# A change to a kernel

A Trainium2 kernel in raw Bass. Each change is traced through the code before it is run; then its result is given, and at the end why.

## The inputs

From the reference program:

~~~python
D_MODEL = 1024
BATCH = 1
SEQ = 256
DEPTH = 2
N_MIXERS = 2
DIFF_HEAD_DIM = 64
DIFF_HEADS = D_MODEL // (2 * DIFF_HEAD_DIM)
MOBA_HEAD_DIM = 64
MOBA_HEADS = D_MODEL // MOBA_HEAD_DIM
MOBA_BLOCK = 256
MOBA_TOPK = 3
Q_BLOCK = 128
MOBA_Q_CHUNK = 16
D_FF = 2816
N_EXPERTS = 8
TOP_K_EXPERTS = 2
D_EXPERT = 3584
NORM_EPS = 1e-6
SUBLN_EPS = 1e-5
N_DIFF_LAYERS = (DEPTH + 1) // 2
N_MOBA_LAYERS = DEPTH // 2
kernel_name = 'hybrid_diffattn_moba_moe_trunk'
_drawn_inputs = setup_inputs
def setup_inputs(seed: int = 0) -> dict:
    key = jax.random.key(seed)
    ks = jax.random.split(key, 18)
    D = D_MODEL
    nrm = jax.random.normal
    return {
        'x': nrm(ks[0], (BATCH, SEQ, D), jnp.float32),
        'norm_mix': 1.0 + 0.02 * nrm(ks[1], (DEPTH, D), jnp.float32),
        'norm_ffn': 1.0 + 0.02 * nrm(ks[2], (DEPTH, D), jnp.float32),
        'diff_w_qkv': nrm(ks[3], (N_DIFF_LAYERS, D, 3 * D), jnp.float32) * D ** -0.5,
        'diff_w_o': nrm(ks[4], (N_DIFF_LAYERS, D, D), jnp.float32) * D ** -0.5,
        'diff_lambda': 0.1 * nrm(ks[5], (N_DIFF_LAYERS, 4, DIFF_HEAD_DIM), jnp.float32),
        'diff_subln': 1.0 + 0.02 * nrm(ks[6], (N_DIFF_LAYERS, 2 * DIFF_HEAD_DIM), jnp.float32),
        'moba_w_qkv': nrm(ks[7], (N_MOBA_LAYERS, D, 3 * D), jnp.float32) * D ** -0.5,
        'moba_w_o': nrm(ks[8], (N_MOBA_LAYERS, D, D), jnp.float32) * D ** -0.5,
        'ffn_w_gate': nrm(ks[9], (N_DIFF_LAYERS, D, D_FF), jnp.float32) * D ** -0.5,
        'ffn_w_up': nrm(ks[10], (N_DIFF_LAYERS, D, D_FF), jnp.float32) * D ** -0.5,
        'ffn_w_down': nrm(ks[11], (N_DIFF_LAYERS, D_FF, D), jnp.float32) * D_FF ** -0.5,
        'moe_router': nrm(ks[12], (N_MOBA_LAYERS, D, N_EXPERTS), jnp.float32) * D ** -0.5,
        'moe_w_gate': nrm(ks[13], (N_MOBA_LAYERS, N_EXPERTS, D, D_EXPERT), jnp.float32) * D ** -0.5,
        'moe_w_up': nrm(ks[14], (N_MOBA_LAYERS, N_EXPERTS, D, D_EXPERT), jnp.float32) * D ** -0.5,
        'moe_w_down': nrm(ks[15], (N_MOBA_LAYERS, N_EXPERTS, D_EXPERT, D), jnp.float32) * D_EXPERT ** -0.5,
        'final_norm': 1.0 + 0.02 * nrm(ks[16], (D,), jnp.float32),
    }
def setup_inputs(seed=0):
    import zlib
    import numpy as np
    out = dict(_drawn_inputs(seed))
    spreads = {}
    factors = {}
    for name, (base, spread) in spreads.items():
        noise = np.random.default_rng([zlib.crc32(name.encode()), seed]).standard_normal(out[name].shape)
        drawn = base * np.exp(spread * noise) if base else spread * noise
        out[name] = __import__('jax').numpy.asarray(drawn.astype(out[name].dtype))
    for name, factor in factors.items():
        out[name] = (out[name] * factor).astype(out[name].dtype)
    return out
~~~

## The kernel

This version passes the check below. Parts that the changes do not touch are left out, as marked.

~~~python
import math
from contextlib import ExitStack
import numpy as np
import concourse.bass as bass
from concourse import mybir
F32 = mybir.dt.float32
F32R = mybir.dt.float32r
I32 = mybir.dt.int32
U32 = mybir.dt.uint32
ALU = mybir.AluOpType
ACT = mybir.ActivationFunctionType
AX = mybir.AxisListType
P = 128
GROUP = 512
RING = 7
HL = 12
AHEAD = 8
# ... lines 18 to 21 left out
def trunk(nc, x, norm_mix, norm_ffn, diff_w_qkv, diff_w_o, diff_lambda, diff_subln, moba_w_qkv, moba_w_o,
          ffn_w_gate, ffn_w_up, ffn_w_down, moe_router, moe_w_gate, moe_w_up, moe_w_down, final_norm, out):
    _, T, D = x.shape
    TB = T // P
    KD = D // P
    FF = ffn_w_gate.shape[2]
    E, DE = moe_w_gate.shape[1], moe_w_gate.shape[3]
    W = 512
    NF = -(-FF // W)
    NE = DE // W
    FBW = W // P
    PAIRS = D // P
    UNITS = PAIRS * TB
# ... lines 35 to 45 left out
    QKV = [("qk", 0), ("v", 0), ("qk", 1), ("qk", 2), ("v", 1), ("qk", 3)]
# ... lines 47 to 51 left out
        for kind, j in QKV:
# ... lines 53 to 100 left out
    MAX_ITEMS = E + 3
# ... lines 102 to 105 left out
    with ExitStack() as ctx:
        def sb(name, shape, dt=F32, stack=ctx):
            return stack.enter_context(nc.sbuf_tensor(name, shape, dt))
        def sem(name):
# ... lines 110 to 121 stand in the diff
        expert_no = sb("expert_no", [P, E])
        xhi = sb("xhi", [P, KD, T], F32R)
        xlo = sb("xlo", [P, KD, T], F32R)
        resT = sb("resT", [P, KD, T])
        rowbuf = sb("rowbuf", [P, TB, D])
        rt = sb("rt", [P, KD, E])
        ident = sb("ident", [P, P])
        ones = sb("ones", [P, P])
        before = sb("before", [P, P])
        slotno = sb("slotno", [P, P])
        gain_rows = sb("gain_rows", [40, P])
        gain_cols = sb("gain_cols", [P, 40])
        small = sb("small", [P, 16])
        ssq = sb("ssq", [P, 2, TB])
        rstd = sb("rstd", [P, 2, TB])
# ... lines 137 to 165 left out
        hid = hidT[:, 0:2, :].rearrange("p b n -> p (b n)")
        hhi = sb("hhi", [P, FBW, T], F32R)
        hlo = sb("hlo", [P, FBW, T], F32R)
        ihi = sb("ihi", [P, KD, P], F32R)
# ... lines 170 to 182 stand in the diff
        logitT = sb("logitT", [2 * E, T])
        count = pickT[:, :].rearrange("p (a t) -> p a t", a=2)
        chosen = sb("chosen", [P, 2, TB, E])
        member = sb("member", [P, TB, E], F32R)
        pos = sb("pos", [P, 3, E])
        over = sb("over", [P, 5 + E])
        over2 = sb("over2", [P, 2 + E])
        over4 = sb("over4", [P, 4 + E])
# ... lines 191 to 206 stand in the diff
        minus_one = sb("minus_one", [P, TB])
        euler = sb("euler", [P, TB])
# ... lines 209 to 211 left out
        psA = ctx.enter_context(nc.psum_tensor("psA", [P, 2, W], F32))
        psB = ctx.enter_context(nc.psum_tensor("psB", [P, 2, W], F32))
# ... lines 214 to 220 stand in the diff
        lam_in = sem("lam_in")
        gain_in = sem("gain_in")
# ... lines 223 to 229 left out
        scales_set = sem("scales_set")
# ... lines 231 to 236 left out
        sq_done = sem("sq_done")
        sq_added = sem("sq_added")
        norm_mm = sem("norm_mm")
        norm_eps = sem("norm_eps")
        norm_set = sem("norm_set")
# ... lines 242 to 274 left out
        block_added = sem("block_added")
        thi_done = sem("thi_done")
# ... lines 277 to 291 stand in the diff
        gather_mm = sem("gather_mm")
# ... lines 293 to 295 left out
        scratch_set = sem("scratch_set")
        pairs_set = sem("pairs_set")
        pairs_out = sem("pairs_out")
        table_in = sem("table_in")
# ... lines 300 to 305 stand in the diff
        pickT_set = sem("pickT_set")
# ... lines 307 to 310 left out
        m_silu = sem("m_silu")
        m_hid = sem("m_hid")
# ... lines 313 to 319 left out
        block = ctx.enter_context(nc.Block())
# ... lines 321 to 330 stand in the diff
            return t[:, :, :].rearrange("p b n -> p (b n)")[:, 0:w * TB]
# ... lines 332 to 339 left out
        def f(ap):
            return ap.bitcast(F32)
# ... lines 342 to 349 left out
        def part_of(t, s, g, size=1):
            slot = t[s % RING]
# ... lines 352 to 380 left out
        GAIN_ROW = (0, 2 * KD, KD, 3 * KD)
        NORM_OF = {0: 0, 2: 1, 3: 2}
        ADDED = {2: 0, 3: 4}
        PARTS = [(half, tb) for half in range(2) for tb in range(TB)]
        def turned(b, q):
            if b == 0:
                return psY[:, q, :]
            return psA[:, q, :] if q < 2 else psY[:, q - 2, :]
        def raw_block(b, q):
# ... lines 390 to 404 stand in the diff
                sp.dma_start(rowbuf[:, tb, :], x[0, tb * P:(tb + 1) * P, :]).then_inc(x_in[tb], 16)
            for s, (src, groups) in enumerate(slots):
# ... lines 407 to 411 left out
                dst = ring[s % RING][:, 0:groups * GROUP]
                if s in paired:
                    dst = dst.rearrange("p (k a n) -> p k a n", a=2, n=T)
                    first = 0
                    if s == 0:
# ... lines 417 to 420 left out
                        first = 6
                    for a in range(2):
                        sp.dma_start(dst[:, first:, a, :], src[:, first:, a, :]).then_inc(slot_full[s % RING], 16)
                else:
                    dst = dst.rearrange("p (k n) -> p k n", n=src.shape[2])
# ... lines 426 to 432 left out
            def item(i, e):
                for j, (kind, c) in enumerate(item_slots):
                    r = (NS + j) % RING
                    if kind == "down":
                        src = moe_w_down[0][e, c * W:(c + 1) * W, :].rearrange("(g p) n -> p g n", p=P)
                    else:
                        w = moe_w_gate if kind == "gate" else moe_w_up
                        src = w[0][e, :, c * W:(c + 1) * W].rearrange("(k p) n -> p k n", p=P)
# ... lines 441 to 460 left out
        def _(act):
# ... lines 462 to 556 left out
            for layer in range(2):
# ... lines 558 to 568 left out
                for t in range(STEPS):
# ... lines 570 to 589 left out
                    for s in ends[layer][t]:
                        kind, j = QKV[s - s0]
# ... lines 592 to 630 left out
            nc.scalar.copy(rt_parts[:, :, 0:E], rt[:, :, :]).then_inc(rt_split, 1)
            nc.scalar.copy(ident_r[:, :], ident[:, :])
            nc.scalar.copy(count[:, 0, :], ones[:, :])
            nc.scalar.copy(count[:, 1, :], before[:, :]).then_inc(count_set, 1)
            def item_split(i, first, last):
                for m in range(first, last, 2):
                    j, g = m // GS, m % GS
                    if g == 0:
# ... lines 639 to 649 stand in the diff
                act.wait_ge(m_hidT, i * NE + (c + 1))
                nc.scalar.copy(hhi[:, :, place_of(c)], psB[:, 1, :].rearrange("p (b t) -> p b t", t=P)).then_inc(m_hhi, 1)
            def raw_hi(first, n):
# ... lines 653 to 666 stand in the diff
                act.wait_ge(block_added, 2 * q + 2)
# ... lines 668 to 675 left out
                raw_hi(k, 1)
# ... lines 677 to 697 stand in the diff
                act.wait_ge(gate_set, i + 1)
                act.wait_ge(y_stored, 16 * (i + 1))
                act.wait_ge(group_used, used_at(i, 0))
                nc.scalar.activation(out_row(0), psY[:, 0:2, :].rearrange("p b n -> p (b n)"), ACT.Copy,
                                     scale=gate_of_slot[:, 0:1]).then_inc(y_out, 1)
                done = AHEAD + 2
                for c in range(NE):
                    stop = GS * (item_slot["gate", c] + 1) + AHEAD
                    item_split(i, done, stop)
# ... lines 707 to 721 stand in the diff
                act.wait_ge(group_used, used_at(n, 4 * half - 4))
                nc.scalar.activation(yhi[:, half * W:(half + 1) * W], psY[:, half, :], ACT.Copy,
                                     scale=gate_of_slot[:, 0:1]).then_inc(yhi_done, 1)
            act.dma_start(gain, final_norm.partition_broadcast(P)).then_inc(gain_in, 16)
            for part, (half, tb) in enumerate(PARTS):
                act.wait_ge(add_done, part + 1)
# ... lines 728 to 731 left out
            for tb in range(TB):
                act.wait_ge(out_gained, tb + 1)
                part = out_row(tb)[:, 0:W]
                nc.scalar.activation(part, part, ACT.Copy, scale=rstd[:, 1, tb:tb + 1]).then_inc(out_first, 1)
        @block.gpsimd
        def _(pool):
            links = [0]
            def link(ins):
                links[0] += 1
                ins.then_inc(chain_pool, 1)
                pool.wait_ge(chain_pool, links[0])
# ... lines 743 to 767 left out
            nc.gpsimd.tensor_tensor(q_scale[:, 1, :], q_scale[:, 1, :], repeat(second_head[:, 0], 1, PAIRS),
                                    ALU.mult).then_inc(scales_set, 1)
            def root(norm, at):
                pool.wait_ge(norm_eps, norm + 1)
                nc.gpsimd.tensor_tensor(at, at, halfneg[:, 0:TB], ALU.pow).then_inc(norm_set, 1)
# ... lines 773 to 779 left out
                root(norm, rstd_all[:, T:T + TB])
# ... lines 781 to 787 stand in the diff
            nc.gpsimd.iota(pairs[:, :, :, 0], pattern=[[0, 2], [P, TB]], base=0, channel_multiplier=1,
# ... lines 789 to 791 left out
            pool.dma_start(x_rows[T:T + 1, :], f(yhi[0:1, :])).then_inc(scratch_set, 16)
            pool.dma_start(table_of.rearrange("(p b) c -> p (b c)", p=P),
                           table[:, :, :].rearrange("p b c -> p (b c)")).then_inc(scratch_set, 16)
            nc.gpsimd.memset(over[:, 0:5], 0.0)
            nc.gpsimd.memset(over2[:, 0:2], 0.0)
            nc.gpsimd.memset(over4[:, 0:4], 0.0)
# ... lines 798 to 805 stand in the diff
            link(tt(over4[:, 4:4 + E], over2[:, 2:2 + E], over2[:, 0:E], ALU.add))
# ... lines 807 to 815 stand in the diff
            link(tt(hit[:, :, :], hit[:, :, :], repeat(over[:, 5:5 + E], 1, 3), ALU.mult))
            link(tt(hit[:, :, :], hit[:, :, :], repeat(expert_no[:, :], 1, 3), ALU.mult))
            for w in (4, 2):
                link(tt(hit[:, :, 0:w], hit[:, :, 0:w], hit[:, :, w:2 * w], ALU.add))
            link(tt(extra_f[:, 1:4], hit[:, :, 0], hit[:, :, 1], ALU.add))
# ... lines 821 to 848 stand in the diff
                                                 pairs[:, a, tb, :], None).then_inc(pairs_out, 16)
            pool.wait_ge(pairs_out, 16 * 4)
            pool.dma_start(table[:, :, :], table_of.rearrange("(b p) c -> p b c", p=P)).then_inc(table_in, 16)
            pool.wait_ge(table_in, 16)
            n = n_items(pool)
            with pool.Fori(0, n) as i:
                pool.wait_ge(y_out, i + 1)
                nc.gpsimd.tensor_copy(gate_of_slot[:, :], table[:, bass.ds(i + 1, 1), 1]).then_inc(gate_set, 1)
                pool.wait_ge(gather_mm, 2 * i + 2)
                nc.gpsimd.tensor_copy(token_of[:, :], table[:, bass.ds(i + 2, 1), 0]).then_inc(token_set, 1)
                pool.wait_ge(table_in, 16)
# ... lines 860 to 865 stand in the diff
            link(tt(last_token[:, 1:2], last_token[:, 1:2], minus_block[:, :], ALU.add))
            for tb in range(TB):
                nc.gpsimd.tensor_scalar(pickT[:, tb * P:(tb + 1) * P], slotno[:, :], last_token[:, tb:tb + 1], None,
                                        ALU.is_equal).then_inc(pickT_set, 1)
            for a in range(2):
                if a:
                    pool.wait_ge(back_in, 16 * TB)
                for tb in range(TB):
                    nc.gpsimd.indirect_dma_start(rowbuf[:, tb, :], None, out_rows_of[:, :],
                                                 bass.IndirectOffsetOnAxis(row_of[:, a, tb:tb + 1], 0),
                                                 compute_op=ALU.add).then_inc(back_in, 16)
# ... lines 877 to 883 left out
        def _(dve):
            links = [0]
            def link(ins):
                links[0] += 1
                ins.then_inc(chain_dve, 1)
                dve.wait_ge(chain_dve, links[0])
# ... lines 890 to 899 left out
            def normed_lo(b, q):
                dve.wait_ge(xhi_done, 4 * b + q + 1)
                for a in range(2):
                    k, col = 2 * q + a, GAIN_ROW[NORM_OF[b]] + 2 * q + a
# ... lines 904 to 907 left out
            def heads_lo(b, first, last):
                for q in range(first, last):
                    bank = turned(b, q)
# ... lines 911 to 921 left out
            def add_squares(norm, q, part):
                dve.wait_ge(sq_done, 4 * norm + q + 1)
                if q >= 2:
                    dve.wait_ge(sq_added, 4 * norm + q - 1)
                nc.vector.tensor_tensor(sq_first, sq_first, part, ALU.add).then_inc(sq_added, 1)
            def sum_squares(norm):
                for q in range(1, KD // 2):
                    add_squares(norm, q, sq_next if norm else raw_sq[q])
                dve.wait_ge(sq_added, 4 * norm + 3)
                nc.vector.tensor_tensor(sq_next[:, 0:T], sq_first[:, 0:T], sq_first[:, T:2 * T], ALU.add).then_inc(sq_added, 1)
            def norm_column(norm):
                dve.wait_ge(norm_mm, norm + 1)
# ... lines 934 to 940 stand in the diff
                for tb in range(TB):
                    ins = nc.vector.tensor_scalar(hidT[:, 3, tb * P:(tb + 1) * P], ident[:, :],
                                                  rstd_all[:, T + tb:T + tb + 1], None, ALU.mult)
# ... lines 944 to 947 left out
            def copy_qk(layer, idx):
# ... lines 949 to 953 left out
                for a in range(2):
                    pair = 2 * j + a
# ... lines 956 to 991 left out
            def output_rows(layer, u):
                pair, tb = u // TB, u % TB
# ... lines 994 to 1131 left out
            def item_halve(i, first, last, step=4):
                for m in range(first, last, step):
                    j, g = m // GS, m % GS
                    dve.wait_ge(hi_done, used_at(i, m + step))
                    nc.vector.tensor_tensor(item_part(wlo, j, g, step), item_part(ring, j, g, step),
                                            f(hi_of(NG + m, step)), ALU.subtract).then_inc(lo_done, step)
            def raw_lo(first, n):
# ... lines 1139 to 1156 stand in the diff
            dve.wait_ge(block_done, 2)
            add_block(psB[:, 0, :], 2, block_added, 2)
# ... lines 1159 to 1161 left out
            for a in range(2):
                r = resT[:, 6 + a, :]
                nc.vector.tensor_tensor(r, psB[:, 1, a * T:(a + 1) * T], r, ALU.add).then_inc(block_added, 1)
# ... lines 1165 to 1229 stand in the diff
                    item_halve(i, done, stop, 4 if c else 2)
                    if c:
                        hidden_lo(i, c - 1)
                    done, stop = stop, GS * (item_slot["up", c] + 1) + AHEAD
# ... lines 1234 to 1247 stand in the diff
                nc.vector.scalar_tensor_tensor(out=ylo[:, ws], in0=psY[:, half, :], scalar=gate_of_slot[:, 0:1],
                                               in1=f(yhi[:, ws]), op0=ALU.mult, op1=ALU.subtract).then_inc(ylo_done, 1)
            dve.wait_ge(back_in, 16 * 2 * TB)
            for part, (half, tb) in enumerate(PARTS):
                dve.wait_ge(scatter_mm, part + 1)
                ps, r = psA[:, half, :] if tb else psY[:, 2 + half, :], rowbuf[:, tb, half * W:(half + 1) * W]
                nc.vector.tensor_tensor(r, ps, r, ALU.add).then_inc(add_done, 1)
# ... lines 1255 to 1264 left out
        def _(pe):
            mm = nc.tensor.matmul
# ... lines 1267 to 1403 left out
            def keep_clock(n, bank=None):
                for _ in range(n):
                    nc.tensor.transpose((psB[:, 1, :] if bank is None else bank)[:, 0:P], ident[:, :], ident[:, :])
# ... lines 1407 to 1485 left out
            for fb in range(4):
# ... lines 1487 to 1490 left out
                if fb == 3:
# ... lines 1492 to 1498 stand in the diff
                for k in range(first, last):
                    pe.wait_ge(tlo_done, k + 1)
                    for which in (0, 1):
                        ins = mm(psA[0:2 * E, 0, 0:T], rt_parts[:, k, :], T_part(which, k, 1),
                                 start=k == 0 and which == 0, stop=k == KD - 1 and which == 1)
# ... lines 1504 to 1546 stand in the diff
                    ins = nc.tensor.transpose(slot_bank(q)[:, (k % 4) * P:(k % 4 + 1) * P], slot_rows[:, k * P:(k + 1) * P],
                                              ident[:, :])
                ins.then_inc(gather_mm, 1)
            def hidden_turn(i, c):
                pe.wait_ge(m_hid, i * NE + (c + 1))
# ... lines 1552 to 1554 left out
            def item_slot_products(i, j):
                kind, c = item_slots[j]
# ... lines 1557 to 1562 left out
                for g in range(GS):
# ... lines 1564 to 1575 left out
                    if kind == "down":
                        half, k = divmod(g, FBW) if j == IS - 1 else (g % 2, g // 2)
                        ins = three(psY[:, half, :], hhi[:, k, place_of(c)], hlo[:, k, place_of(c)], wh, wl,
                                    c == 0 and k == 0, c == NE - 1 and k == FBW - 1)
                    else:
                        ps = (psA if kind == "gate" else psB)[:, 0, :]
# ... lines 1582 to 1594 stand in the diff
                    item_slot_products(i, j)
                    if kind == "gate" and c:
# ... lines 1597 to 1621 left out
~~~

## The check

Each version is built for the chip and then run in the instruction-level simulator with its race detector on. The run must end, and the outputs must be finite and agree with the reference within bounds. A version can fail by a data race, a semaphore race, a deadlock, NaN or inf, wrong values, a read of memory that it has not written, or a refusal by the build. The simulator fills memory that was never written with NaN and refuses most reads of bytes that still belong to an earlier tile.

## Change 1, to the kernel above

~~~diff
--- before.py
+++ after.py
@@ -110,12 +110,11 @@
             return ctx.enter_context(nc.semaphore(name))
         ring, wlo = [], []
         for slot in range(RING):
-            if slot == 3:
-                whi = sb("whi", [P, HL, GROUP], F32R)
             raw = ExitStack()
             ring.append(sb(f"ring{slot}", [P, SLOT], F32, raw))
             raw.close()
             wlo.append(sb(f"wlo{slot}", [P, SLOT], F32R))
+        whi = sb("whi", [P, HL, GROUP], F32R)
         items = ExitStack()
         slot_rows = sb("slot_rows", [P, D], F32, items)
         items.close()
@@ -170,13 +169,14 @@
         ilo = sb("ilo", [P, KD, P], F32R)
         yhi = sb("yhi", [P, D], F32R)
         ylo = sb("ylo", [P, D], F32R)
-        pick = sb("pick", [P, TB, P], F32R)
+        pick = sb("pick", [P, TB, P])
         pickT = sb("pickT", [P, T], F32R)
-        eqA = sb("eqA", [P, TB, P])
+        sum_parts = sb("sum_parts", [2 * E, E])
+        first = sb("first", [P, TB])
+        rs_of_slot = sb("rs_of_slot", [P, 1])
         ident_r = sb("ident_r", [P, P], F32R)
         gate_of_slot = sb("gate_of_slot", [P, 1])
         rt_parts = sb("rt_parts", [P, KD, 2 * E], F32R)
-        logit = sb("logit", [P, TB, E])
         top = sb("top", [P, TB, E])
         top_at = sb("top_at", [P, TB, E], U32)
         top_atf = sb("top_atf", [P, TB, E])
@@ -191,16 +191,14 @@
         over_before = sb("over_before", [P, E])
         far = sb("far", [P, TB, E])
         jump = sb("jump", [P, E])
-        key_jump = sb("key_jump", [P, 2, TB])
         jump_base = sb("jump_base", [P, E])
         first_place = sb("first_place", [P, E])
         place = sb("place", [P, TB, E])
         taken = sb("taken", [P, 2, TB, E])
         hit = sb("hit", [P, 3, E])
-        key = sb("key", [P, 2, TB])
-        pairs = sb("pairs", [P, 2, TB, 2])
+        pairs = sb("pairs", [P, 2, TB, 3])
         row_of = sb("row_of", [P, 2, TB], U32)
-        table = sb("table", [P, MAX_ITEMS + 2, 2])
+        table = sb("table", [P, MAX_ITEMS + 2, 3])
         token_of = sb("token_of", [P, 1], U32)
         last_token = sb("last_token", [P, TB])
         minus_block = sb("minus_block", [P, 1])
@@ -214,7 +212,7 @@
         psY = ctx.enter_context(nc.psum_tensor("psY", [P, 4, W], F32))
         x_rows = nc.dram_tensor("x_rows", [T + 1, D], F32, kind="Internal").ap()
         out_rows_of = nc.dram_tensor("out_rows_of", [(MAX_ITEMS + 1) * P, D], F32, kind="Internal").ap()
-        table_of = nc.dram_tensor("table_of", [(MAX_ITEMS + 2) * P, 2], F32, kind="Internal").ap()
+        table_of = nc.dram_tensor("table_of", [(MAX_ITEMS + 2) * P, 3], F32, kind="Internal").ap()
         x_in = [sem(f"x_in{tb}") for tb in range(TB)]
         head_in = [sem(f"head_in{j}") for j in range(3)]
         gains_in = sem("gains_in")
@@ -277,15 +275,13 @@
         tlo_done = sem("tlo_done")
         rowT_mm = sem("rowT_mm")
         rows_set = sem("rows_set")
+        rows_next = sem("rows_next")
         logit_mm = sem("logit_mm")
         logitT_out = sem("logitT_out")
         count_set = sem("count_set")
-        rowhi_done = sem("rowhi_done")
-        rowlo_done = sem("rowlo_done")
-        logit_half = sem("logit_half")
         member_set = sem("member_set")
         pos_mm = sem("pos_mm")
-        place_set = sem("place_set")
+        first_set = sem("first_set")
         pos_set = sem("pos_set")
         table_set = sem("table_set")
         pick_set = sem("pick_set")
@@ -300,6 +296,7 @@
         token_set = sem("token_set")
         slot_rows_in = sem("slot_rows_in")
         gate_set = sem("gate_set")
+        rs_set = sem("rs_set")
         y_out = sem("y_out")
         y_stored = sem("y_stored")
         back_in = sem("back_in")
@@ -321,10 +318,6 @@
         def repeat(ap, dim, n):
             layout = [list(d) for d in ap.ap]
             return bass.AP(ap.tensor, ap.offset, layout[:dim] + [[0, n]] + layout[dim:])
-        def half_rows(t, half):
-            return t[:, :, :].rearrange("p k t -> p (k t)").rearrange("p (b h n) -> p b h n", b=TB, n=W)[:, :, half, :]
-        def row_parts(t, tb):
-            return t[:, :, :].rearrange("p k t -> p (k t)")[:, tb * D:(tb + 1) * D]
         def place_of(c):
             return slice(c % 2 * P, c % 2 * P + P)
         def flat(t, w):
@@ -390,15 +383,15 @@
             return psY[:, q, :] if b == 0 else blocks(resT, 2 * q, 2)
         def four(ps):
             return ps[:, :, :].rearrange("p b (a t) -> p (b a) t", t=T)
-        def half_of(t, half):
-            return t[:, :, half * W:(half + 1) * W]
-        def half_of_bank(half):
-            return psY[:, 2 - 2 * half:4 - 2 * half, :]
+        def row_bank(half, tb):
+            return psY[:, tb, :] if half == 0 else (psY[:, 2, :], psB[:, 1, :])[tb]
         sq_first, sq_next = blocks(hidT, 0, 2), blocks(hidT, 2, 2)
         raw_sq = (sq_first, sq_next, rowbuf[:, 1, 0:W], rowbuf[:, 1, W:D])
-        SUMMED = 4 * 3 + 2
+        SUMMED = 4 * 3 + 3
         def slot_bank(q):
             return psY[:, 2 + q, :]
+        def first_bank(q):
+            return psA[:, 1, :] if q == 0 else slot_bank(q)
         @block.sync
         def _(sp):
             for tb in range(TB):
@@ -639,11 +632,11 @@
                         act.wait_ge(slot_full[(NS + j) % RING], slot_landed(i, j))
                     act.wait_ge(group_used, used_at(i, m + 2 - HL))
                     nc.scalar.copy(hi_of(NG + m, 2), item_part(ring, j, g, 2)).then_inc(hi_done, 2)
-            def gather_hi(i, q):
+            def gather_hi(i, q, bank):
                 act.wait_ge(gather_mm, 2 * i + (q + 1))
                 for a in range(4):
                     col = GAIN_ROW[3] + 4 * q + a
-                    ins = nc.scalar.activation(ihi[:, 4 * q + a, :], slot_bank(q)[:, a * P:(a + 1) * P], ACT.Copy,
+                    ins = nc.scalar.activation(ihi[:, 4 * q + a, :], bank[:, a * P:(a + 1) * P], ACT.Copy,
                                                scale=gain_cols[:, col:col + 1])
                 ins.then_inc(ihi_done, 1)
             def hidden_hi(i, c):
@@ -653,14 +646,6 @@
                 nc.scalar.copy(T_part(0, first, n), blocks(resT, first, n)).then_inc(thi_done, n)
             def raw_square(q):
                 nc.scalar.activation(raw_sq[q], blocks(resT, 2 * q, 2), ACT.Square, scale=D ** -0.5).then_inc(sq_done, 1)
-            def rows_out(half):
-                act.wait_ge(rowT_mm, 2 * half + 2)
-                nc.scalar.copy(half_of(rowbuf, half), half_of_bank(half)).then_inc(rows_set, 1)
-            def rows_hi(half):
-                act.wait_ge(rows_set, half + 1)
-                for tb in range(TB):
-                    nc.scalar.activation(half_rows(xhi, half)[:, tb, :], rowbuf[:, tb, half * W:(half + 1) * W],
-                                         ACT.Copy, scale=rstd[:, 0, tb:tb + 1]).then_inc(rowhi_done, 1)
             split_to(NG)
             item_split(0, 0, AHEAD - 2)
             for q in range(2):
@@ -677,21 +662,20 @@
             raw_square(3)
             act.wait_ge(logit_mm, 1)
             nc.scalar.copy(logitT[:, :], psA[0:2 * E, 0, 0:T]).then_inc(logitT_out, 1)
+            act.wait_ge(rowT_mm, TB)
+            act.wait_ge(sq_added, SUMMED - 1)
+            nc.scalar.copy(rowbuf[:, :, 0:W], psY[:, 0:TB, :]).then_inc(rows_set, 1)
+            nc.scalar.activation(small[:, 8:9], ones[:, 0:1], ACT.Silu)
+            act.wait_ge(pos_mm, 2)
+            nc.scalar.copy(pos[:, TB, :], psB[:, 0, 0:E]).then_inc(pos_set, 1)
+            act.wait_ge(first_set, 1)
+            nc.scalar.copy(pos[:, 0:TB, :], psA[:, 0, 0:TB * E].rearrange("p (b e) -> p b e", e=E)).then_inc(pos_set, 1)
             item_split(0, AHEAD - 2, AHEAD)
-            act.wait_ge(sq_added, SUMMED)
-            rows_out(0)
             act.wait_ge(zero_set, 1)
             act.dma_start(out_rows_of[E * P:(MAX_ITEMS + 1) * P, :].rearrange("(b p) n -> p b n", p=P),
                           repeat(f(yhi[:, :]), 1, MAX_ITEMS + 1 - E)).then_inc(y_stored, 16)
-            nc.scalar.activation(small[:, 8:9], ones[:, 0:1], ACT.Silu)
-            act.wait_ge(norm_set, 4)
-            rows_hi(0)
-            act.wait_ge(place_set, 1)
-            nc.scalar.copy(pos[:, :, :], psA[:, 0, 0:3 * E].rearrange("p (b e) -> p b e", e=E)).then_inc(pos_set, 1)
-            rows_out(1)
-            rows_hi(1)
             for q in range(2):
-                gather_hi(0, q)
+                gather_hi(0, q, first_bank(q))
             n = n_items(act)
             with act.Fori(0, n) as i:
                 item_split(i, AHEAD, AHEAD + 2)
@@ -707,15 +691,17 @@
                     done = stop
                     if c:
                         hidden_hi(i, c - 1)
+                    if c == 0:
+                        act.wait_ge(rs_set, i + 1)
                     act.wait_ge(group_used, used_at(i, stop - AHEAD))
-                    nc.scalar.activation(hid, psA[:, 0, :], ACT.Silu).then_inc(m_silu, 1)
+                    nc.scalar.activation(hid, psA[:, 0, :], ACT.Silu, scale=rs_of_slot[:, 0:1]).then_inc(m_silu, 1)
                 stop = LAST_TURN + AHEAD
                 item_split(i, done, stop)
                 hidden_hi(i, NE - 1)
-                gather_hi(i + 1, 0)
+                gather_hi(i + 1, 0, slot_bank(0))
                 item_split(i, stop, IG)
                 item_split(i + 1, 0, AHEAD // 2)
-                gather_hi(i + 1, 1)
+                gather_hi(i + 1, 1, slot_bank(1))
                 item_split(i + 1, AHEAD // 2, AHEAD)
             act.wait_ge(gate_set, n + 1)
             for half in range(2):
@@ -781,7 +767,7 @@
             pool.wait_ge(turn_done, 12)
             nc.gpsimd.memset(gate_of_slot[:, :], 0.0).then_inc(gate_set, 1)
             nc.gpsimd.memset(table[:, :, 0], float(T))
-            nc.gpsimd.memset(table[:, :, 1], 0.0)
+            nc.gpsimd.memset(table[:, :, 1:3], 0.0)
             nc.gpsimd.memset(minus_block[:, :], -float(P))
             nc.gpsimd.memset(minus_one[:, :], -1.0)
             nc.gpsimd.memset(euler[:, :], math.e)
@@ -798,8 +784,11 @@
             nc.gpsimd.tensor_scalar(first_place[:, :], expert_no[:, :], float(P), None, ALU.mult)
             nc.gpsimd.tensor_scalar(jump_base[:, :], expert_no[:, :], -float(P), float(P * (E - 1)), ALU.mult,
                                     ALU.add).then_inc(scales_set, 1)
+            tt = nc.gpsimd.tensor_tensor
+            tt(sum_parts[:, :], ident[0:2 * E, 0:E], ident[0:2 * E, E:2 * E], ALU.add).then_inc(scales_set, 1)
+            pool.wait_ge(sq_done, 4 * 3 + 2)
+            tt(raw_sq[0], raw_sq[0], raw_sq[1], ALU.add).then_inc(sq_added, 1)
             root(3, rstd[:, 0, :])
-            tt = nc.gpsimd.tensor_tensor
             pool.wait_ge(pos_set, 1)
             link(nc.gpsimd.tensor_scalar(over[:, 5:5 + E], pos[:, 2, :], float(P), None, ALU.is_gt))
             link(tt(over2[:, 2:2 + E], over[:, 4:4 + E], over[:, 3:3 + E], ALU.add))
@@ -807,9 +796,10 @@
             link(tt(over_before[:, :], over4[:, 4:4 + E], over4[:, 0:E], ALU.add))
             link(tt(extra_f[:, 0:1], over_before[:, E - 1:E], over[:, 4 + E:5 + E], ALU.add))
             nc.gpsimd.tensor_copy(extra[:, 0:1], extra_f[:, 0:1]).then_inc(table_set, 1)
-            pool.wait_ge(rowhi_done, 2 * TB)
+            pool.wait_ge(rows_set, 1)
+            pool.wait_ge(rows_next, 1)
             for tb in range(TB):
-                pool.dma_start(x_rows[tb * P:(tb + 1) * P, :], f(row_parts(xhi, tb))).then_inc(scratch_set, 16)
+                pool.dma_start(x_rows[tb * P:(tb + 1) * P, :], rowbuf[:, tb, :]).then_inc(scratch_set, 16)
             for s in range(3):
                 ins = nc.gpsimd.tensor_scalar(hit[:, s, :], over_before[:, :], float(s), None, ALU.is_equal)
             link(ins)
@@ -821,28 +811,26 @@
             nc.gpsimd.tensor_copy(extra[:, 1:4], extra_f[:, 1:4]).then_inc(table_set, 1)
             link(nc.gpsimd.tensor_scalar(jump[:, :], over_before[:, :], float(P), None, ALU.mult))
             link(tt(jump[:, :], jump[:, :], jump_base[:, :], ALU.add))
+            pool.wait_ge(pos_set, 2)
             link(nc.gpsimd.tensor_scalar(far[:, :, :], pos[:, 0:TB, :], float(P), None, ALU.is_ge))
             link(tt(far[:, :, :], far[:, :, :], repeat(jump[:, :], 1, TB), ALU.mult))
-            pool.wait_ge(pick_set, 2)
-            link(tt(taken[:, :, :, :], chosen[:, :, :, :], repeat(far[:, :, :], 1, 2), ALU.mult))
+            link(tt(place[:, :, :], pos[:, 0:TB, :], repeat(first_place[:, :], 1, TB), ALU.add))
+            link(tt(place[:, :, :], place[:, :, :], far[:, :, :], ALU.add))
+            link(tt(taken[:, :, :, :], chosen[:, :, :, :], repeat(place[:, :, :], 1, 2), ALU.mult))
             for w in (4, 2, 1):
                 link(tt(taken[:, :, :, 0:w], taken[:, :, :, 0:w], taken[:, :, :, w:2 * w], ALU.add))
-            link(tt(key_jump[:, :, :], key[:, :, :], taken[:, :, :, 0], ALU.add))
-            link(nc.gpsimd.tensor_scalar(key_jump[:, :, :], key_jump[:, :, :], float(P), None, ALU.add))
-            link(nc.gpsimd.tensor_copy(row_of[:, :, :], key_jump[:, :, :]))
+            link(nc.gpsimd.tensor_scalar(taken[:, :, :, 0], taken[:, :, :, 0], float(P), None, ALU.add))
+            link(nc.gpsimd.tensor_copy(row_of[:, :, :], taken[:, :, :, 0]))
+            for a in range(2):
+                nc.gpsimd.tensor_copy(pairs[:, a, :, 2], rstd[:, 0, :])
             link(tt(wtmp[:, 0, :], top[:, :, 1], top[:, :, 0], ALU.subtract))
             link(tt(wtmp[:, 0, :], wtmp[:, 0, :], rstd[:, 0, :], ALU.mult))
             link(tt(wtmp[:, 0, :], euler[:, :], wtmp[:, 0, :], ALU.pow))
             link(nc.gpsimd.tensor_scalar(wtmp[:, 1, :], wtmp[:, 0, :], 1.0, None, ALU.add))
             link(tt(pairs[:, 0, :, 1], wtmp[:, 1, :], minus_one[:, :], ALU.pow))
             tt(pairs[:, 1, :, 1], pairs[:, 0, :, 1], wtmp[:, 0, :], ALU.mult).then_inc(pairs_set, 1)
-            pool.wait_ge(rowlo_done, 2)
+            pool.wait_ge(pairs_set, 1)
             pool.wait_ge(scratch_set, 16 * 4)
-            for tb in range(TB):
-                pool.dma_start(x_rows[tb * P:(tb + 1) * P, :], f(row_parts(xlo, tb)),
-                               accum_op=ALU.add).then_inc(scratch_set, 16)
-            pool.wait_ge(pairs_set, 1)
-            pool.wait_ge(scratch_set, 16 * 6)
             for a in range(2):
                 for tb in range(TB):
                     nc.gpsimd.indirect_dma_start(table_of[:, :], bass.IndirectOffsetOnAxis(row_of[:, a, tb:tb + 1], 0),
@@ -860,6 +848,8 @@
                 pool.wait_ge(token_set, i + 1)
                 nc.gpsimd.indirect_dma_start(slot_rows[:, :], None, x_rows[:, :],
                                              bass.IndirectOffsetOnAxis(token_of[:, 0:1], 0)).then_inc(slot_rows_in, 16)
+                pool.wait_ge(m_hid, i * NE + NE)
+                nc.gpsimd.tensor_copy(rs_of_slot[:, :], table[:, bass.ds(i + 2, 1), 2]).then_inc(rs_set, 1)
             nc.gpsimd.tensor_copy(last_token[:, 0:1], table[:, bass.ds(n, 1), 0])
             link(nc.gpsimd.tensor_copy(last_token[:, 1:2], table[:, bass.ds(n, 1), 0]))
             pool.wait_ge(y_stored, 16 * (n + 1))
@@ -934,7 +924,7 @@
                 if norm < 3:
                     dst, src = rstd_all[:, T:T + TB], psY[:, 3, T:T + TB]
                 else:
-                    dst, src = rstd[:, 0, :], psB[:, 0, 0:TB * 64].rearrange("p (b n) -> p b n", n=64)[:, :, 0]
+                    dst, src = rstd[:, 0, :], psY[:, 3, 0:TB * 64].rearrange("p (b n) -> p b n", n=64)[:, :, 0]
                 nc.vector.tensor_scalar(dst, src, EPS, None, ALU.add).then_inc(norm_eps, 1)
             def norm_diagonals(norm):
                 dve.wait_ge(norm_set, norm + 1)
@@ -1139,18 +1129,11 @@
                 dve.wait_ge(thi_done, first + n)
                 nc.vector.tensor_tensor(T_part(1, first, n), blocks(resT, first, n), f(T_part(0, first, n)),
                                         ALU.subtract).then_inc(tlo_done, n)
-            def rows_lo(half):
-                for tb in range(TB):
-                    dve.wait_ge(rowhi_done, TB * half + (tb + 1))
-                    ins = nc.vector.scalar_tensor_tensor(
-                        out=half_rows(xlo, half)[:, tb, :], in0=rowbuf[:, tb, half * W:(half + 1) * W],
-                        scalar=rstd[:, 0, tb:tb + 1], in1=f(half_rows(xhi, half)[:, tb, :]), op0=ALU.mult, op1=ALU.subtract)
-                ins.then_inc(rowlo_done, 1)
             halve_to(NG)
             dve.wait_ge(rt_split, 1)
             nc.vector.tensor_tensor(rt_parts[:, :, E:2 * E], rt[:, :, :], f(rt_parts[:, :, 0:E]),
                                     ALU.subtract).then_inc(rt_split, 1)
-            item_halve(0, 0, AHEAD // 2, 2)
+            item_halve(0, 0, AHEAD - 2, 2)
             dve.wait_ge(block_done, 1)
             for q in range(2):
                 add_block(psA[:, q, :], q, block_added, 2)
@@ -1165,65 +1148,55 @@
             raw_lo(4, 2)
             for a in range(2):
                 raw_lo(6 + a, 1)
-            for q in range(2):
-                dve.wait_ge(sq_done, 4 * 3 + 2 * q + 2)
-                if q:
-                    dve.wait_ge(sq_added, SUMMED - 1)
-                nc.vector.tensor_tensor(raw_sq[q], raw_sq[2 * q], raw_sq[2 * q + 1], ALU.add).then_inc(sq_added, 1)
+            dve.wait_ge(sq_done, 4 * 3 + 4)
+            dve.wait_ge(sq_added, SUMMED - 2)
+            nc.vector.tensor_tensor(raw_sq[1], raw_sq[2], raw_sq[3], ALU.add).then_inc(sq_added, 1)
+            dve.wait_ge(sq_added, SUMMED - 1)
+            nc.vector.tensor_tensor(raw_sq[0], raw_sq[0], raw_sq[1], ALU.add).then_inc(sq_added, 1)
             dve.wait_ge(logit_mm, 2)
-            pair = psA[:, 1, 0:2 * TB * E].rearrange("p (b h e) -> p b h e", h=2, e=E)
-            nc.vector.tensor_copy(logit[:, :, :], pair[:, :, 0, :]).then_inc(logit_half, 1)
-            dve.wait_ge(logit_half, 1)
-            link(nc.vector.tensor_tensor(logit[:, :, :], pair[:, :, 1, :], logit[:, :, :], ALU.add))
             for tb in range(TB):
-                ins = nc.vector.max(top[:, tb, :], logit[:, tb, :])
+                ins = nc.vector.max(top[:, tb, :], psA[:, 1, tb * E:(tb + 1) * E])
             link(ins)
             for tb in range(TB):
-                ins = nc.vector.max_index(top_at[:, tb, :], top[:, tb, :], logit[:, tb, :])
+                ins = nc.vector.max_index(top_at[:, tb, :], top[:, tb, :], psA[:, 1, tb * E:(tb + 1) * E])
             link(ins)
             link(nc.vector.tensor_copy(top_atf[:, :, :], top_at[:, :, :]))
             link(nc.vector.tensor_tensor(chosen[:, :, :, :], repeat(repeat(expert_no[:, :], 1, TB), 1, 2),
                                          repeat(top_atf[:, :, 0:2].rearrange("p b a -> p a b"), 3, E), ALU.is_equal))
             nc.vector.tensor_tensor(member[:, :, :], chosen[:, 0, :, :], chosen[:, 1, :, :], ALU.add).then_inc(member_set, 1)
             norm_column(3)
-            dve.wait_ge(scales_set, 2)
+            dve.wait_ge(member_set, 1)
             dve.wait_ge(pos_mm, 1)
-            nc.vector.tensor_tensor(place[:, :, :], psA[:, 0, 0:TB * E].rearrange("p (b e) -> p b e", e=E),
-                                    repeat(first_place[:, :], 1, TB), ALU.add).then_inc(place_set, 1)
-            dve.wait_ge(place_set, 1)
-            link(nc.vector.tensor_tensor(taken[:, :, :, :], chosen[:, :, :, :], repeat(place[:, :, :], 1, 2), ALU.mult))
-            link(nc.vector.tensor_reduce(out=key[:, :, :], in_=taken[:, :, :, :], axis=AX.X, op=ALU.add))
-            def first_one_hots():
-                for tb in range(TB):
-                    ins = nc.vector.tensor_scalar(eqA[:, tb, :], slotno[:, :], key[:, 0, tb:tb + 1], None, ALU.is_equal)
-                ins.then_inc(pick_set, 1)
-            def one_hots():
-                dve.wait_ge(pick_set, 1)
-                for tb in range(TB):
-                    ins = nc.vector.scalar_tensor_tensor(
-                        out=pick[:, tb, :], in0=slotno[:, :], scalar=key[:, 1, tb:tb + 1], in1=eqA[:, tb, :],
-                        op0=ALU.is_equal, op1=ALU.add)
-                ins.then_inc(pick_set, 1)
-            def gather_lo(i, q):
+            nc.vector.scalar_tensor_tensor(
+                out=first[:, :], in0=psA[:, 0, 0:TB * E].rearrange("p (b e) -> p b e", e=E)[:, :, 0], scalar=1.0,
+                in1=f(member[:, :, 0]), op0=ALU.add, op1=ALU.mult).then_inc(first_set, 1)
+            dve.wait_ge(first_set, 1)
+            for tb in range(TB):
+                nc.vector.tensor_scalar(pick[:, tb, :], slotno[:, :], first[:, tb:tb + 1], -1.0, ALU.subtract,
+                                        ALU.is_equal).then_inc(pick_set, 1)
+            dve.wait_ge(sq_added, SUMMED)
+            for tb in range(TB):
+                dve.wait_ge(rowT_mm, TB + tb + 1)
+                ins = nc.vector.tensor_copy(rowbuf[:, tb, W:D], row_bank(1, tb))
+            ins.then_inc(rows_next, 1)
+            def gather_lo(i, q, bank):
                 dve.wait_ge(ihi_done, 2 * i + (q + 1))
                 for a in range(4):
                     k, col = 4 * q + a, GAIN_ROW[3] + 4 * q + a
                     nc.vector.scalar_tensor_tensor(
-                        out=ilo[:, k, :], in0=slot_bank(q)[:, a * P:(a + 1) * P], scalar=gain_cols[:, col:col + 1],
+                        out=ilo[:, k, :], in0=bank[:, a * P:(a + 1) * P], scalar=gain_cols[:, col:col + 1],
                         in1=f(ihi[:, k, :]), op0=ALU.mult, op1=ALU.subtract).then_inc(ilo_done, 1)
             def hidden_lo(i, c):
                 dve.wait_ge(m_hhi, i * NE + (c + 1))
                 nc.vector.tensor_tensor(hlo[:, :, place_of(c)], psB[:, 1, :].rearrange("p (b t) -> p b t", t=P),
                                         f(hhi[:, :, place_of(c)]), ALU.subtract).then_inc(m_hlo, 1)
-            first_one_hots()
-            one_hots()
-            rows_lo(0)
-            rows_lo(1)
-            gather_lo(0, 0)
+            dve.wait_ge(norm_mm, 5)
+            nc.vector.tensor_copy(rs_of_slot[:, :], psB[:, 0, T:T + 1]).then_inc(rs_set, 1)
+            gather_lo(0, 0, first_bank(0))
             n = n_items(dve)
             with dve.Fori(0, n) as i:
-                gather_lo(i, 1)
-                item_halve(i, AHEAD // 2, AHEAD, 2)
+                gather_lo(i, 1, slot_bank(1))
+                item_halve(i, AHEAD - 2, AHEAD, 2)
                 done = AHEAD
                 for c in range(NE):
                     stop = GS * (item_slot["gate", c] + 1) + AHEAD
@@ -1234,14 +1207,18 @@
                     item_halve(i, done, stop)
                     done = stop
                     dve.wait_ge(m_silu, i * NE + (c + 1))
+                    if c == 0:
+                        dve.wait_ge(rs_set, i + 1)
                     dve.wait_ge(group_used, used_at(i, stop - AHEAD))
-                    nc.vector.tensor_tensor(hid, psB[:, 0, :], hid, ALU.mult).then_inc(m_hid, 1)
+                    nc.vector.scalar_tensor_tensor(out=hid, in0=psB[:, 0, :], scalar=rs_of_slot[:, 0:1], in1=hid,
+                                                   op0=ALU.mult, op1=ALU.mult).then_inc(m_hid, 1)
                 stop = LAST_TURN + AHEAD
                 item_halve(i, done, stop)
                 hidden_lo(i, NE - 1)
-                gather_lo(i + 1, 0)
+                gather_lo(i + 1, 0, slot_bank(0))
                 item_halve(i, stop, IG)
                 item_halve(i + 1, 0, AHEAD // 2)
+                item_halve(i + 1, AHEAD // 2, AHEAD - 2, 2)
             for half in range(2):
                 ws = slice(half * W, (half + 1) * W)
                 dve.wait_ge(yhi_done, half + 1)
@@ -1492,7 +1469,7 @@
                     ins.then_inc(group_used, 5)
             def turn_rows(half, tb):
                 for k in range(4 * half, 4 * half + 4):
-                    ins = nc.tensor.transpose(half_of_bank(half)[:, tb, k % 4 * P:(k % 4 + 1) * P],
+                    ins = nc.tensor.transpose(row_bank(half, tb)[:, k % 4 * P:(k % 4 + 1) * P],
                                               resT[:, k, tb * P:(tb + 1) * P], ident[:, :])
                 ins.then_inc(rowT_mm, 1)
             def logits(first, last):
@@ -1504,43 +1481,37 @@
                 return ins
             pe.wait_ge(rt_split, 2)
             logits(0, 4)
-            keep_clock(4, psA[:, 1, :])
+            turn_rows(0, 0)
             logits(4, KD).then_inc(logit_mm, 1)
-            for tb in range(TB):
-                turn_rows(0, tb)
+            turn_rows(0, 1)
+            pe.wait_ge(scales_set, 3)
             pe.wait_ge(logitT_out, 1)
             for tb in range(TB):
-                ins = nc.tensor.transpose(psA[:, 1, 2 * tb * E:2 * (tb + 1) * E], logitT[:, tb * P:(tb + 1) * P],
-                                          ident[0:2 * E, 0:2 * E])
+                ins = mm(psA[:, 1, tb * E:(tb + 1) * E], logitT[:, tb * P:(tb + 1) * P], sum_parts[:, :], start=True, stop=True)
             ins.then_inc(logit_mm, 1)
+            for tb in range(TB):
+                turn_rows(1, tb)
             pe.wait_ge(sq_added, SUMMED)
-            for q in range(2):
-                for tb in range(TB):
-                    for a in range(2):
-                        ins = mm(psB[:, 0, tb * 64:(tb + 1) * 64], raw_sq[q][:, a * T + tb * P:a * T + (tb + 1) * P], ones[:, 0:64],
-                                 start=q == 0 and tb == 0 and a == 0, stop=q == 1 and a == 1, skip_group_check=True)
+            for tb in range(TB):
+                for a in range(2):
+                    ins = mm(psY[:, 3, tb * 64:(tb + 1) * 64], raw_sq[0][:, a * T + tb * P:a * T + (tb + 1) * P], ones[:, 0:64],
+                             start=a == 0, stop=a == 1)
             ins.then_inc(norm_mm, 1)
             pe.wait_ge(count_set, 1)
             pe.wait_ge(member_set, 1)
             mm(psA[:, 0, 0:E], count[:, 1, :], member[:, 0, :], start=True, stop=True)
             mm(psA[:, 0, E:2 * E], count[:, 1, :], member[:, 1, :], start=True, stop=False)
-            mm(psA[:, 0, E:2 * E], count[:, 0, :], member[:, 0, :], start=False, stop=True)
-            mm(psA[:, 0, 2 * E:3 * E], count[:, 0, :], member[:, 0, :], start=True, stop=False)
-            mm(psA[:, 0, 2 * E:3 * E], count[:, 0, :], member[:, 1, :], start=False, stop=True).then_inc(pos_mm, 1)
-            for tb in range(TB):
-                turn_rows(1, tb)
-            rows_hi = xhi[:, :, :].rearrange("p k t -> p (k t)")
-            rows_lo = xlo[:, :, :].rearrange("p k t -> p (k t)")
-            def gather_part(q, part):
-                rows_ = (rows_hi, rows_lo)[part]
+            mm(psA[:, 0, E:2 * E], count[:, 0, :], member[:, 0, :], start=False, stop=True).then_inc(pos_mm, 1)
+            mm(psB[:, 0, 0:E], count[:, 0, :], member[:, 0, :], start=True, stop=False)
+            mm(psB[:, 0, 0:E], count[:, 0, :], member[:, 1, :], start=False, stop=True).then_inc(pos_mm, 1)
+            def gather_first(q):
                 for tb in range(TB):
+                    if q == 0:
+                        pe.wait_ge(pick_set, tb + 1)
                     for k in range(4 * q, 4 * q + 4):
-                        ins = mm(slot_bank(q)[:, (k % 4) * P:(k % 4 + 1) * P],
-                                 rows_[:, tb * D + k * P:tb * D + (k + 1) * P], pick[:, tb, :],
-                                 start=part == 0 and tb == 0 and k % 4 == 0, stop=part == 1 and tb == TB - 1,
-                                 skip_group_check=True)
-                if part:
-                    ins.then_inc(gather_mm, 1)
+                        ins = mm(first_bank(q)[:, (k % 4) * P:(k % 4 + 1) * P], rowbuf[:, tb, k * P:(k + 1) * P], pick[:, tb, :],
+                                 start=tb == 0 and k % 4 == 0, stop=tb == TB - 1, skip_group_check=True)
+                ins.then_inc(gather_mm, 1)
             def turn_slots(i, q):
                 pe.wait_ge(slot_rows_in, 16 * i)
                 for k in range(4 * q, 4 * q + 4):
@@ -1582,13 +1553,16 @@
                         ins = three(ps, ihi[:, g, :], ilo[:, g, :], wh, wl, g == 0, g == KD - 1)
                     if g % 2:
                         ins.then_inc(group_used, 2)
-            keep_clock(9)
-            pe.wait_ge(pick_set, 2)
-            for q in range(2):
-                pe.wait_ge(rowhi_done, TB * (q + 1))
-                gather_part(q, 0)
-                pe.wait_ge(rowlo_done, q + 1)
-                gather_part(q, 1)
+            pe.wait_ge(rows_set, 1)
+            gather_first(0)
+            pe.wait_ge(norm_set, 4)
+            pe.wait_ge(pos_set, 2)
+            for tb in range(TB):
+                ins = mm(psB[:, 0, T:T + 1], pick[:, tb, :], rstd[:, 0, tb:tb + 1], start=tb == 0, stop=tb == TB - 1)
+            ins.then_inc(norm_mm, 1)
+            pe.wait_ge(rows_next, 1)
+            gather_first(1)
+            pe.wait_ge(rs_set, 1)
             n = n_items(pe)
             with pe.Fori(0, n) as i:
                 for j, (kind, c) in enumerate(item_slots):
~~~

### Trace

1. Hunks in order.
 - `whi` is allocated after the seven slots.
 - `pick` becomes F32. `eqA`, `logit`, `key_jump` and `key` go. `sum_parts`, `first` and `rs_of_slot` come. `pairs`, `table` and `table_of` get a third column.
 - Semaphores: `rows_next`, `first_set`, `rs_set` are new. `rowhi_done`, `rowlo_done`, `logit_half`, `place_set` go.
 - `row_bank` and `first_bank` name the new PSUM banks; `SUMMED` is 15.
 - Act: new row copy, split `pos` copies, later `item_split(0, 6, 8)`, `scale=rs_of_slot` in Silu.
 - Pool: `sum_parts`, one square sum, raw rows to `x_rows`, place arithmetic, `rs_of_slot` per item.
 - Vector: norm column from psY bank 3, top-k from psA bank 1, `first`/`pick`, second row half, earlier halving.
 - PE: new order of turns, `sum_parts` product, F32 gather, an rstd product.

2. Space and aliasing. Removed per partition: `eqA` 1024 B, `logit` 64 B, two keys of 16 B each. Added: 32 + 8 + 4 B, `pairs` 16 B, `table` 13*4 = 52 B. Net smaller. `slot_rows` still overlays `expert_no` and the front of `xhi`. Its first write follows `gather_mm >= 2`, which PE raises after the `moba_w_o` products (the last readers of `xhi`) and after `pick_set`, which follows Vector's `chosen` read. Pool's own reads are earlier on its queue, before many chain waits.

3. Square sums. Norms 0 to 2 leave `sq_added` at 12. Pool waits `sq_done` 14, adds squares 1 into 0: 13. Vector waits `sq_done` 16 and `sq_added` 13, then overwrites `raw_sq[1]`, which Pool has finished reading: 14. It waits 14 and forms `raw_sq[0]`: 15. Can two increments race for one value? Vector has waited for the preceding value before its 14 and its 15, and Pool's is behind Act's raw squares, so no. Four quarters are summed once each.

4. Reuse of `rowbuf`. `raw_sq[2]` and `[3]` lie in `rowbuf[:, 1]`. Act writes `rowbuf[:, :, 0:W]` after `SUMMED - 1` = 14, when Vector's read of both is complete. Vector writes `W:D` after 15. Closed.

5. Row turns. `turn_rows(0, 0)` now sits inside the logit accumulation. It reads resT blocks 0 to 3 after `tlo_done` 4, and writes psY bank 0 while the open group is in psA bank 0. The Trainium skill's PSUM page makes zero regions per bank and quadrant, so the sum survives. `rowT_mm`: 1, 2 for half 0, 3, 4 for half 1. Act waits 2 and copies banks 0 and 1; Vector waits 3 for psY bank 2 and 4 for psB bank 1. psB bank 1 was last read by the block add of resT 6 and 7, before `tlo_done` 8, which PE has met. Earlier attention use of psY is in left-out lines; its results feed the projection that precedes these turns.

6. Logits. `sum_parts` is [16, 8], ident columns 0:8 plus 8:16, so row e and row 8+e both select e. Product: hi plus lo logits, token on partition. Is it written before PE reads? `scales_set` goes 1, 2, 3, and PE waits 3. The second `start=True` in psA bank 1 clears only bits; the first product is finished data. `max` and `max_index` each take 8 elements and one PSUM tensor, legal for Vector.

7. The removed `dve.wait_ge(scales_set, 2)` guarded `slotno`-like constants. Vector now waits `logit_mm` 2, raised by PE after `scales_set` 3. The order remains.

8. Norm column. PE writes psY[:, 3, 0:128] in two groups, one complete before the next start. Vector reads columns 0 and 64 after `norm_mm` 4. `gather_first(1)` overwrites this bank only after `norm_set` 4, which Pool raises behind `norm_eps` 4. Closed.

9. Counts. `pos_mm` 1 covers psA bank 0, `pos_mm` 2 psB bank 0. Vector reads psA bank 0 after 1 and raises `first_set`; Act reads that bank only after `first_set`, so no two-engine collision there. PE's next psA bank 0 write follows `pos_set` 2. Act's first copy fills `pos[:, 2, :]`, and Pool's first use after `pos_set` 1 is exactly that row; `pos[:, 0:2]` is used after 2.

10. `first` = (rank + 1) * member of expert 0. `pick` is 1 where slotno - first == -1, i.e. slot = rank. A non-member gives slot -1, never present; rank 128 and above has no match either. Item 0 is expert 0's first block, so this agrees with table block 1.

11. First gather. rowbuf and `pick` are both F32. q=0 writes psA bank 1: Vector's last reads there ended at a chain wait before `pick_set`. Start only on the first of four column ranges: the rest find clear bits, overwrite, and tb=1 adds. The rstd product writes psB[:, 0, 256:257] after `pos_set` 2, when Act has read bank 0. Vector copies it after `norm_mm` 5. PE waits `rs_set` 1 before the loop reuses psB bank 0. `rows_next` protects psY bank 2 and psB bank 1 before slot turns and hidden turns.

12. Waiting cycle at the start? Act: `logit_mm` 1, `rowT_mm` 2, `sq_added` 14, `pos_mm` 2, `first_set` 1. PE before `pos_mm` 2 needs `logitT_out`, `scales_set` 3, `sq_added` 15, `member_set`. Vector supplies 15 before waiting `logit_mm` 2, and then `first_set` needs only `pos_mm` 1 and `norm_mm` 4. Pool's `root` needs `norm_eps`. No cycle.

13. Place arithmetic. row = sum over chosen of (pos + 128e + far*jump) + 128, as before by distribution. `chosen` and `top` reach Pool through `first_set` and `pos_set` 2. Every dependent step is linked. Column 2 of `pairs` is copied from rstd, followed by linked instructions and `pairs_set`; the DMA waits for it. `scratch_set`: zero row, table, two row blocks, 16*4; the accumulating DMAs and their 6 are gone together.

14. Table with three columns: both sides of the store are [128, 39]. Unused slots hold token 256, gate 0, scale 0, so Silu gets 0 * 0, finite.

15. Item loop. Could `rs_of_slot` be stale or overwritten early? Item 0: `rs_set` 1 from Vector. Pool at i=0 issues the next gather, then waits `m_hid` 7, and writes table block 2 column 2: `rs_set` 2, awaited by Act and Vector at i=1. Middle i=3: after `m_hid` 28 block 5, value 5, awaited at i=4. Last: block n+1, within 13, unused. Silu's reads precede `m_hid` through `m_silu`, so every reader has finished. Item i's `m_hid` needs nothing Pool issues after that wait, and the slot gather precedes it: no deadlock.

16. Algebra. Hidden rows have slots on partitions, so Silu(rs*gate) and up*rs*silu equal the normalised form; the gain is still in `gain_cols`. `rowbuf` keeps the raw residual for the final adds.

17. Halving. Prologue 0..6 by 2 needs `hi_done` up to 6, given by Act's early `item_split(0, 0, 6)`. Loop head 6..8; tail 0..4, then 4..6. Act's tail splits i+1's 4..8 after `gather_hi(i+1, 1)`, which needs only PE's turn. PE's turn does not need those halves. Item n's extra halves touch data Act already split. Where `gain` lies is left out, so its overlap cannot be judged from these lines.

18. Weighing. No fault was met. Riskiest new access: Pool's rewrite of the single `rs_of_slot`, closed by `pool.wait_ge(m_hid, i * NE + NE)` and the `rs_set` waits. Residual doubt lies in left-out lines (a remaining use of a removed name, psY's earlier readers). The forecast is a pass.

Verdict before the run: it passes the check (chance of passing: 83 in 100).

### Result

The version passed the check. It also gave the right result on a Trainium2 chip.

## Why change 1 passed

A near version failed with a semaphore race:

~~~text
SemaphoreRace: DVE (I-2849) increments semaphore 170:rows_set from 1 to 2 and is not ordered after PE (I-7302)'s wait for it >= 1, which can be met by Activation (I-1212) (incremented it to 1) and also by this update: on hardware the wait may pass after either.
~~~

From that version to this one:

~~~diff
--- before.py
+++ after.py
@@ -115,8 +115,8 @@
             raw.close()
             wlo.append(sb(f"wlo{slot}", [P, SLOT], F32R))
+        whi = sb("whi", [P, HL, GROUP], F32R)
         items = ExitStack()
         slot_rows = sb("slot_rows", [P, D], F32, items)
         items.close()
-        whi = sb("whi", [P, HL, GROUP], F32R)
         expert_no = sb("expert_no", [P, E])
         xhi = sb("xhi", [P, KD, T], F32R)
@@ -276,4 +276,5 @@
         rowT_mm = sem("rowT_mm")
         rows_set = sem("rows_set")
+        rows_next = sem("rows_next")
         logit_mm = sem("logit_mm")
         logitT_out = sem("logitT_out")
@@ -796,5 +797,6 @@
             link(tt(extra_f[:, 0:1], over_before[:, E - 1:E], over[:, 4 + E:5 + E], ALU.add))
             nc.gpsimd.tensor_copy(extra[:, 0:1], extra_f[:, 0:1]).then_inc(table_set, 1)
-            pool.wait_ge(rows_set, 2)
+            pool.wait_ge(rows_set, 1)
+            pool.wait_ge(rows_next, 1)
             for tb in range(TB):
                 pool.dma_start(x_rows[tb * P:(tb + 1) * P, :], rowbuf[:, tb, :]).then_inc(scratch_set, 16)
@@ -1177,5 +1179,5 @@
                 dve.wait_ge(rowT_mm, TB + tb + 1)
                 ins = nc.vector.tensor_copy(rowbuf[:, tb, W:D], row_bank(1, tb))
-            ins.then_inc(rows_set, 1)
+            ins.then_inc(rows_next, 1)
             def gather_lo(i, q, bank):
                 dve.wait_ge(ihi_done, 2 * i + (q + 1))
@@ -1559,5 +1561,5 @@
                 ins = mm(psB[:, 0, T:T + 1], pick[:, tb, :], rstd[:, 0, tb:tb + 1], start=tb == 0, stop=tb == TB - 1)
             ins.then_inc(norm_mm, 1)
-            pe.wait_ge(rows_set, 2)
+            pe.wait_ge(rows_next, 1)
             gather_first(1)
             pe.wait_ge(rs_set, 1)
~~~

The riskiest point is the hand-over of `rowbuf`, which two engines fill. Scalar copies columns 0:512 and raises `rows_set`. Vector copies 512:1024 and now raises `rows_next`. PE's `pe.wait_ge(rows_set, 1)` before `gather_first(0)` therefore has one possible source, the copy whose bytes that gather reads. `pe.wait_ge(rows_next, 1)` then guards `gather_first(1)`, and Pool waits for both before it stores to `x_rows`.

In the near version Vector's copy also raised `rows_set`. Vector waits for `sq_added` 15 and `rowT_mm` 3 and 4, and none of these needs Scalar's row copy to be finished. Either engine could give the first increment. The message names this pair: DVE (I-2849) going from 1 to 2 is not ordered after PE (I-7302)'s wait for 1, which Activation (I-1212) can also meet. On a chip the first gather could start on columns Scalar had not written; that outcome was not run. The diff also allocates `whi` before `slot_rows`. In the near version `whi` came after `items.close()` and so shared bytes with `slot_rows`. The message names neither buffer, and that move does not bear on the `rows_set` race.

The rule comes from the message: a partial wait must not be satisfiable by either of two increments with no order between them. `rs_set` also has two incrementers, but Pool raises it to 2 only after `m_hid` 7. Vector reaches that only through products PE issues after `pe.wait_ge(rs_set, 1)`, so that wait has one source.

The trace in hindsight. The forecast was right. Steps 4 and 5 order the `rowbuf` writes and the bank reads. Step 11 says only "`rows_next` protects psY bank 2 and psB bank 1" and never asks who raises `rows_set` and `rows_next`, the point the near version fails on. Step 3 asks that question, but for `sq_added`. Step 15 orders the `rs_of_slot` data; the two sources of `rs_set` are not tested as a semaphore.

One reason is wrong. Step 7: "guarded `slotno`-like constants"; the printed read directly after the removed wait was `repeat(first_place[:, :], 1, TB)`, now a Pool read. Its ordering still holds.

Steps 5 and 17 left psY's earlier readers and the place of `gain` to unprinted lines; the pass settles both for the checker.

To carry over. When a buffer's fill is split between two engines, list every incrementer of the semaphore behind each partial wait, and check that either each engine has its own semaphore or the later increment is ordered after that wait or after the increments that the wait counts.
